# A change to a kernel

A Trainium2 kernel in raw Bass. Each change is traced through the code before it is run; then its result is given, and at the end why.

## The inputs

From the reference program:

~~~python
D_MODEL = 1024
BATCH = 1
SEQ = 1024
DEPTH = 2
DEC_BATCH = 8
DEC_SEQ = 4
PAST_LEN = 512
PAGE_SIZE = 128
HEAD_DIM = 128
N_MIXERS = 2
DIL_GROUPS = ((128, 1), (512, 4), (2048, 16))
N_GROUPS = len(DIL_GROUPS)
HEADS_PER_GROUP = 4
N_HEADS_A = N_GROUPS * HEADS_PER_GROUP
WIDTH_A_QKV = N_HEADS_A * HEAD_DIM
WIDTH_A_OUT = HEADS_PER_GROUP * HEAD_DIM
N_MEM = 256
MEM_HEADS = 4
WIDTH_MEM = MEM_HEADS * HEAD_DIM
N_HEADS_B = 8
WIDTH_B = N_HEADS_B * HEAD_DIM
CONV_W = 4
CHUNK = 64
BRANCH_A = WIDTH_A_OUT + WIDTH_MEM
BRANCH_B = WIDTH_B + WIDTH_MEM
IN_A = 3 * WIDTH_A_QKV + WIDTH_MEM + BRANCH_A
IN_B = 3 * WIDTH_B + 2 * N_HEADS_B + WIDTH_MEM + BRANCH_B
N_LAYERS_A = (DEPTH + 1) // 2
N_LAYERS_B = DEPTH // 2
N_BUCKETS = 32
MAX_EXACT = N_BUCKETS // 2
MAX_DIST = 2048
EPS = 1e-6
NEG = -1e30
SCALE = HEAD_DIM ** -0.5
kernel_name = 'dilated_swa_gated_delta_hybrid_step'
_drawn_inputs = setup_inputs
def setup_inputs(seed: int = 0) -> dict:
    key = jax.random.key(seed)
    ks = iter(jax.random.split(key, 32))
    def nrm(shape, scale):
        return jax.random.normal(next(ks), shape, jnp.float32) * scale
    def win(g):
        return (N_LAYERS_A, DEC_BATCH, min(DIL_GROUPS[g][0], PAST_LEN), HEADS_PER_GROUP, HEAD_DIM)
    mem_shape = (DEPTH, DEC_BATCH, N_MEM, MEM_HEADS, HEAD_DIM)
    dt = jnp.exp(jax.random.uniform(next(ks), (N_LAYERS_B, N_HEADS_B), jnp.float32,
                                    math.log(1e-3), math.log(1e-1)))
    return {
        'x_prompt': nrm((BATCH, SEQ, D_MODEL), 1.0),
        'x_sample': nrm((DEC_BATCH, DEC_SEQ, D_MODEL), 1.0),
        'cache_win_k0': nrm(win(0), 1.0),
        'cache_win_v0': nrm(win(0), 1.0),
        'cache_win_k1': nrm(win(1), 1.0),
        'cache_win_v1': nrm(win(1), 1.0),
        'cache_win_k2': nrm(win(2), 1.0),
        'cache_win_v2': nrm(win(2), 1.0),
        'state_conv': nrm((N_LAYERS_B, DEC_BATCH, CONV_W - 1, 3 * WIDTH_B), 1.0),
        'state_delta': nrm((N_LAYERS_B, DEC_BATCH, N_HEADS_B, HEAD_DIM, HEAD_DIM), 0.1),
        'cache_mem_k': nrm(mem_shape, 1.0),
        'cache_mem_v': nrm(mem_shape, 1.0),
        'mem_prompt': nrm((BATCH, N_MEM, D_MODEL), 1.0),
        'norm_w': 1.0 + nrm((DEPTH, D_MODEL), 0.02),
        'final_norm_w': 1.0 + nrm((D_MODEL,), 0.02),
        'rel_bias': nrm((N_BUCKETS, N_HEADS_A), 0.5),
        'w_in_a': nrm((N_LAYERS_A, D_MODEL, IN_A), D_MODEL ** -0.5),
        'w_out_a': nrm((N_LAYERS_A, BRANCH_A, D_MODEL), BRANCH_A ** -0.5),
        'w_in_b': nrm((N_LAYERS_B, D_MODEL, IN_B), D_MODEL ** -0.5),
        'conv_w': nrm((N_LAYERS_B, CONV_W, 3 * WIDTH_B), CONV_W ** -0.5),
        'a_log': jnp.log(jax.random.uniform(next(ks), (N_LAYERS_B, N_HEADS_B), jnp.float32, 1.0, 16.0)),
        'dt_bias': jnp.log(jnp.expm1(dt)),
        'o_norm_w': 1.0 + nrm((N_LAYERS_B, HEAD_DIM), 0.02),
        'w_out_b': nrm((N_LAYERS_B, BRANCH_B, D_MODEL), BRANCH_B ** -0.5),
        'w_mem_kv': nrm((DEPTH, D_MODEL, 2 * WIDTH_MEM), D_MODEL ** -0.5),
    }
def setup_inputs(seed=0):
    import zlib
    import numpy as np
    out = dict(_drawn_inputs(seed))
    spreads = {}
    factors = {}
    for name, (base, spread) in spreads.items():
        noise = np.random.default_rng([zlib.crc32(name.encode()), seed]).standard_normal(out[name].shape)
        drawn = base * np.exp(spread * noise) if base else spread * noise
        out[name] = jnp.asarray(drawn.astype(out[name].dtype))
    for name, factor in factors.items():
        out[name] = (out[name] * factor).astype(out[name].dtype)
    return out
~~~

## The kernel

This version passes the check below. Parts that the changes do not touch are left out, as marked.

~~~python
import math
from contextlib import ExitStack
import numpy as np
import concourse.bass as bass
from concourse import mybir
from concourse.alu_op_type import AluOpType as ALU
F32 = mybir.dt.float32
ACT = mybir.ActivationFunctionType
AX = mybir.AxisListType.X
P = 128
D = 1024
KD = D // P
# ... lines 13 to 16 left out
TOK = SEQ + NS
E = 128
H = 4
# ... lines 20 to 22 left out
HB = 8
WB = HB * E
NMEM = 256
# ... lines 26 to 29 left out
SCALE = E ** -0.5
# ... lines 31 to 85 left out
def after(eng, sem, value):
    if not isinstance(value, int) or value > 0:
        eng.wait_ge(sem, value)
# ... lines 89 to 108 left out
def build(nc, ins, outs):
# ... lines 110 to 121 left out
    sb = nc.alloc_sbuf_tensor("arena", [P, size], F32)
# ... lines 123 to 156 left out
    M_BLOCKS = [(0, 0), (0, 1), (0, 2), (0, 3), (1, 0), (1, 1), (1, 2), (2, 0), (2, 1), (1, 3), (3, 0), (3, 1),
                (2, 2), (2, 3), (3, 2), (3, 3)]
    M_AT = {x: n for n, x in enumerate(M_BLOCKS)}
# ... lines 160 to 172 left out
    mkT = take(2 * H, NMEM)
# ... lines 174 to 183 left out
    bank = [nc.alloc_psum_tensor(f"bank{i}", [P, 512], F32) for i in range(8)]
# ... lines 185 to 249 left out
    (eps_set, id_in, w_in, sq, root, normed, tr, ev_a, ev_v, mem_ev, mem_tr, mem_tev, rel_in, rel_set, tab_mm) = (
        sem(f"in_{n}") for n in ("eps_set", "ident", "w_in", "sq", "root", "normed", "tr", "ev_a", "ev_v", "mem_read",
# ... lines 252 to 313 left out
    def _(pe):
        def turn(b):
            pe.wait_ge(mem_ev, b + 1)
            after(pe, mem_tev, b)
            src = mkT[:, b, :] if b < 4 else vT_m[:, b % 2]
# ... lines 319 to 322 left out
        def tile(n):
            r, x = rows_in(n), TILES.index(n)
            if n < XT:
                pe.wait_ge(normed, n + 1)
# ... lines 327 to 365 left out
    def _(act):
# ... lines 367 to 374 left out
        for kind, n in FRONT:
# ... lines 376 to 383 left out
            elif kind == "block":
# ... lines 385 to 389 left out
                dst = mkT[:, n, :] if n < 4 else vT_m[:, n % 2]
                nc.scalar.copy(dst, bank[4 + n % 2][:, 0:NMEM]).then_inc(mem_ev, 1)
    @block.vector
    def _(dve):
        own = Chain(nc, dve, "in_dve")
        def norm(n):
# ... lines 396 to 400 left out
            nc.vector.scalar_tensor_tensor(out=xs[0:r, n], in0=xs[0:r, n], scalar=stat[0:r, 32 + n:33 + n],
                                           in1=wb[0:r], op0=ALU.mult, op1=ALU.mult).then_inc(normed, 1)
# ... lines 403 to 519 left out
    m1_ev, m1_tr, m1_tev = (sem(f"mem1_{n}") for n in ("read", "turned", "turned_read"))
    (pj_done, pj_read, sc_done, sc_read, mx_done, p_done, p_norm, t_done, t_read, pv_done, o_read,
     og_out, og_in, comb_w, comb_e, comb_o) = (sem(n) for n in (
         "piece_done", "piece_read", "scores_done", "scores_read", "max_done", "probs_done", "probs_normed",
         "turned", "turned_read", "values_done", "values_read",
# ... lines 525 to 584 left out
    def _(pe):
        def piece(s, j, ks=range(KD)):
            i, part_ = j // 3, j % 3
            b = 3 * s + i
            if ks[0] == 0:
                if part_ == 0:
                    ring.wait(pe, B0 + b)
                after(pe, pj_read, 3 * b + part_ - 2)
            for k in ks:
                m = nc.tensor.matmul(bank[part_][:, 0:PART], ring.slots[:, (B0 + b) % RING, k, :],
                                     part_in(k, part_), start=k == 0, stop=k == KD - 1)
            if ks[-1] == KD - 1:
                m.then_inc(pj_done if part_ < 2 else ring.used, 1)
        def beside(s, parts):
            if s + 1 < NSTAGE:
                for j, k in parts:
                    piece(s + 1, j, (k,))
# ... lines 602 to 608 left out
        def mem_turn(b):
            pe.wait_ge(m1_ev, b + 1)
            after(pe, m1_tev, b)
            src = mkT[:, H + b, :] if b < 4 else vT_m[:, b % 2]
# ... lines 613 to 620 left out
        def scores(s, u):
            g, x = s % 4, unit(s, u)
            q = permuted(qkv[:, s % 2, 0], g if g < 3 else 0, u)
            after(pe, sc_read, x - 1)
            if g == 3:
                k, c = mkT[:, s // 4, :], 0
            elif wide(g, u):
                c = 0
                o = (u - 1) * P if g == 0 else 2 * P * (u % 4)
                k = qkv[:, s % 2, 1, o:o + 2 * P]
            else:
                c, k = P, permuted(qkv[:, s % 2, 1], g, u)
            nc.tensor.matmul(sB[x % 2][:, c:256], q, k, start=True, stop=True).then_inc(sc_done, 1)
        def turn_probs(s, u):
            g, x, h = s % 4, unit(s, u), s // 4
            e = EBASE[g] + 56 * h + ENT[g] - (8 if g < 3 else 12) + u
            if g == 3:
                pe.wait_ge(p_norm, 8 * h + u + 1)
            else:
                pe.wait_ge(p_done, x + 1)
            cs = (0, 1) if wide(g, u) else (1,)
            turn(e, [(c, pr[:, x % 2, c * P:(c + 1) * P]) for c in cs])
        def values(s, u):
            g, x, h = s % 4, unit(s, u), s // 4
            e = EBASE[g] + 56 * h + ENT[g] - (8 if g < 3 else 12) + u
            cs = (0, 1) if wide(g, u) else (1,)
            pe.wait_ge(t_read, e + 1)
            after(pe, o_read, x)
            for c in cs:
                w = pT[:, x % 2, c * P:(c + 1) * P]
                if g == 3:
                    m = nc.tensor.matmul(oB[:, 0:P], mv[:, c, h * E:(h + 1) * E], w,
                                         start=c == cs[0], stop=c == 1)
                else:
                    m = nc.tensor.matmul(oB[:, 0:P], w, vtok[:, kprev(g, u) if c == 0 else u, :],
                                         start=c == cs[0], stop=c == 1)
            m.then_inc(pv_done, 1)
# ... lines 658 to 673 left out
        piece(0, 0)
        last_mem_turn()
        for j in range(1, 9):
            piece(0, j)
        pe.wait_ge(mem_tev, NMB)
        pe.wait_ge(tab_row, 9)
        piece(1, 0)
        for s in range(NSTAGE):
            h, g = s // 4, s % 4
            pe.wait_ge(pj_read, 9 * (s + 1))
            if g < 3:
                e = EBASE[g] + 56 * h
                for t in range(4):
                    beside(s, PARTS[max(t - 2, 0):max(t - 1, 0)])
                    turn(e + t, [(c, permuted(qkv[:, s % 2, 2], g, 2 * t + c)) for c in range(2)])
                for t, us in enumerate(((6, 7), (4, 5)) if g == 0 else ((4, 5), (6, 7)) if g == 1 else
                                       ((0, 1), (2, 3), (4, 5), (6, 7))):
                    beside(s, PARTS[t + 2:t + 3])
                    turn(e + 4 + t, [(c, permuted(qkv[:, s % 2, 1], g, us[c])) for c in range(2)])
            for u in range(8):
                scores(s, u)
                if u:
                    turn_probs(s, u - 1)
                beside(s, parts_beside(g, u))
                if s == NSTAGE - 1:
                    mem_block(u)
                if u:
                    values(s, u - 1)
                if u and s == NSTAGE - 1:
                    mem_turn(u - 1)
            turn_probs(s, 7)
            if s + 2 < NSTAGE:
                piece(s + 2, 0, range(KD - 4 if g == 3 else KD))
            if s == NSTAGE - 1:
                mem_turn(7)
            values(s, 7)
            if g == 3:
                pe.wait_ge(comb_o, h + 1)
                for t in range(4):
                    turn(EBASE[3] + 56 * h + 8 + t, [(c, ocomb[:, 2 * t + c, :]) for c in range(2)])
                    if s + 2 < NSTAGE:
                        piece(s + 2, 0, (KD - 4 + t,))
# ... lines 716 to 718 left out
    def _(act):
        def piece(s, j):
# ... lines 721 to 758 left out
        for j in range(9):
            piece(0, j)
        for s in range(NSTAGE):
            more = s + 1 < NSTAGE
            if more:
                piece(s + 1, 0)
            for u in range(8):
# ... lines 766 to 771 left out
                if more:
                    for j in ended_beside(s % 4, u):
                        piece(s + 1, j)
                else:
# ... lines 776 to 778 left out
                    nc.scalar.copy(mkT[:, H + u, :] if u < 4 else vT_m[:, u % 2], bank[u % 2][:, 0:NMEM]
                                   ).then_inc(m1_ev, 1)
    @block.vector
    def _(dve):
        own = Chain(nc, dve, "dve_a")
        def turned(e, dst, w=256, lo=0):
            dve.wait_ge(t_done, e + 1)
            nc.vector.tensor_copy(dst, tB[e % 2][:, lo:lo + w]).then_inc(t_read, 1)
        def top(s, u):
            g, x, h = s % 4, unit(s, u), s // 4
            c = 0 if wide(g, u) else P
            dve.wait_ge(sc_done, x + 1)
            after(dve, p_done, x - 1)
            if g == 3:
                i = nc.vector.tensor_scalar(sS[:, x % 2, :], sB[x % 2][:, 0:256], SCALE, None, ALU.mult)
            else:
                bias = b2[:, h, :] if g == 2 else b01[:, g * H + h, c:256]
                i = nc.vector.scalar_tensor_tensor(out=sS[:, x % 2, c:256], in0=sB[x % 2][:, c:256], scalar=SCALE,
                                                   in1=bias, op0=ALU.mult, op1=ALU.add)
            i.then_inc(sc_read, 1)
            dve.wait_ge(sc_read, x + 1)
            nm = stat[:, u:u + 1] if g == 3 else (ow if g else og[0])[:, u, E:E + 1]
            nc.vector.reduce_max(nm, sS[:, x % 2, c:256], axis=AX, negate=True).then_inc(mx_done, 1)
        def normed(s, u):
            g, x, h = s % 4, unit(s, u), s // 4
            if g == 3:
                dve.wait_ge(p_done, x + 1)
                own(nc.vector.reciprocal(stat[:, 16 + u:17 + u], stat[:, 8 + u:9 + u]))
                nc.vector.tensor_scalar(pr[:, x % 2, :], pr[:, x % 2, :], stat[:, 16 + u:17 + u], None,
                                        ALU.mult).then_inc(p_norm, 1)
        def probs_turned(s, u):
# ... lines 810 to 812 left out
            turned(e, pT[:, x % 2, c:256], 256 - c, c)
        def outputs(s, u):
            g, x, h = s % 4, unit(s, u), s // 4
            dve.wait_ge(pv_done, x + 1)
            if g == 3:
                i = nc.vector.tensor_tensor(brT[:, H + h, u * P:(u + 1) * P], oB[:, 0:P],
                                            qkv[:, s % 2, 2, u * P:(u + 1) * P], ALU.mult)
            else:
                i = nc.vector.tensor_copy((ow if g else og[0])[:, u, 0:E], oB[:, 0:P])
            i.then_inc(o_read, 1)
# ... lines 823 to 846 left out
        for s in range(NSTAGE):
            h, g = s // 4, s % 4
            e = EBASE[g] + 56 * h
            if g < 3:
                after(dve, kv_out, 16 * (8 * h + (0, 2, 4)[g]))
                for t in range(4):
                    turned(e + t, vtok[:, 2 * t:2 * t + 2, :])
                for t, u in enumerate(((6, 4) if g == 0 else (4, 6) if g == 1 else (0, 2, 4, 6))):
                    turned(e + 4 + t, ktok[:, u:u + 2, :])
# ... lines 856 to 866 left out
            for u in range(8):
                top(s, u)
                if u:
                    probs_turned(s, u - 1)
                normed(s, u)
                if u:
                    outputs(s, u - 1)
# ... lines 874 to 880 left out
            outputs(s, 7)
# ... lines 882 to 888 left out
    def _(pool):
        own = Chain(nc, pool, "pool_a")
        pool.wait_ge(normed, NT + 1)
# ... lines 892 to 926 left out
    kT = mkT[:, 0:H, :].rearrange("p a b -> p (a b)").rearrange("p (n c) -> p n c", c=512)
# ... lines 928 to 944 left out
    (zz, qz, ktd, nsd, nev, std, ssr, smx, sexp, sn, ptv, vd, oc, ob) = (
        sem(f"wa_{n}") for n in ("zeroed", "queries_spread", "turned", "new_scores", "new_read", "scores", "scores_read",
                                 "max", "exp", "softmax", "probs_spread", "values", "sums_copied", "sample_out"))
    (w_in, yd, yds, ya, sq, root, nm, tr, eva, evv, spd, spr) = (sem(f"wa_{n}") for n in (
        "norm_w_in", "y_done", "sample_y_done", "y_added", "squared", "root", "normed", "x_turned", "read_act", "read_dve",
# ... lines 950 to 1028 left out
    def _(pe):
# ... lines 1030 to 1033 left out
        def scores(a, i):
            w = turns[("key", a, i)]
            g = SETS[a][0][tiles[a][i][1]][1]
            pe.wait_ge(krd[w % 2], w // 2 + 1)
            if i == in_set[a][g][0] and (a, g) != (0, 0):
                pe.wait_ge(qz, 1 if not a else 2 + g)
            if (a, i) == (1, 0):
                pe.wait_ge(ssr, 1)
            for h in range(H):
                x = nc.tensor.matmul(bank[BS][h * NS:(h + 1) * NS, g * P:(g + 1) * P], own_rows(a, i, h),
                                     kT[:, w % 2, h * P:(h + 1) * P],
                                     start=i == in_set[a][g][0], stop=i == in_set[a][g][-1])
            x.then_inc(std, 1)
        def turn_probs(a):
            pe.wait_ge(sn, a + 1)
            for part_ in range(2 - a):
                o = turn_bank(("probs", a, part_))
                n = 4 if not part_ and not a else 2
                for k in range(n):
                    x = nc.tensor.transpose(o[:, k * P:(k + 1) * P], S_a[a][:, 4 * part_ + k, :], ident)
                x.then_inc(ktd, 1)
# ... lines 1055 to 1059 left out
        def values(a, i):
            b = bank[BS if a else BV]
            j = NTL[0] + NTL[1] + nth[(a, i)]
            cache_in(j)
            if not i:
                pe.wait_ge(ptv, (6, 8)[a])
                pe.wait_ge(ssr, a + 1)
                if not a:
                    for g in range(3):
                        nc.tensor.matmul(b[:, 0:P], pn[g], vn[g], start=g == 0, stop=False)
            for h in range(H):
                x = nc.tensor.matmul(b[h * NS:(h + 1) * NS, 0:P], own_rows(a, i, h), tile_cols(j, h),
                                     start=a == 1 and i == 0, stop=i == NTL[a] - 1)
            x.then_inc(vd, 1)
        def sample_step(t):
# ... lines 1075 to 1092 left out
            elif kind == "probs":
                turn_probs(a)
            elif kind == "val":
                values(a, i)
# ... lines 1097 to 1159 left out
        while t < LAST:
# ... lines 1161 to 1167 left out
            for x in both:
                if kind_at(x) == "key":
                    scores(*steps[x][1:])
# ... lines 1171 to 1228 left out
    def _(dve):
# ... lines 1230 to 1241 left out
        def normed(n):
            r = rows(n)
            dve.wait_ge(root, n + 1)
            own(nc.vector.reciprocal(stat[0:r, 32 + n:33 + n], stat[0:r, 16 + n:17 + n]))
            if not n:
                dve.wait_ge(w_in, 16)
                dve.wait_ge(mem_out, 64)
            after(dve, tr, 2 * (n - 1))
            nc.vector.scalar_tensor_tensor(out=xo[0:r, n % 2], in0=xs[0:r, n % 2], scalar=stat[0:r, 32 + n:33 + n],
                                           in1=wb[0:r], op0=ALU.mult, op1=ALU.mult).then_inc(nm, 1)
# ... lines 1252 to 1258 left out
        def row_max(a):
# ... lines 1260 to 1262 left out
            if a:
                nc.vector.tensor_scalar(S_a[1], v(bank[BS]), SCALE, None, ALU.mult).then_inc(ssr, 1)
            else:
                dve.wait_ge(nsd, 1)
                own(nc.vector.scalar_tensor_tensor(out=S_a[0][:, 0:6:2, :], in0=v(bank[BS]), scalar=SCALE,
                                                   in1=bias_s[:, 0:6:2, :], op0=ALU.mult, op1=ALU.add))
                nc.vector.scalar_tensor_tensor(out=S_a[0][:, 1:6:2, :], in0=v(bank[BV]), scalar=SCALE,
                                               in1=bias_s[:, 1:6:2, :], op0=ALU.mult, op1=ALU.add).then_inc(ssr, 1)
            dve.wait_ge(ssr, a + 1)
            nc.vector.reduce_max(sm_[:, a, 0:1], S_a[a].rearrange("p a b -> p (a b)"), axis=AX, negate=True
# ... lines 1273 to 1308 left out
        for t in range(LAST):
# ... lines 1310 to 1342 left out
            if u == U_NORM:
                normed(S_ROW)
# ... lines 1345 to 1348 left out
            if event(t, NM_AT) is not None:
                normed(event(t, NM_AT))
# ... lines 1351 to 1353 left out
        normed(LAST_ROW)
# ... lines 1355 to 1368 left out
    X = [None] + [sb_row.rearrange("p (c e) -> p c e", e=32) for sb_row in
# ... lines 1370 to 1377 left out
    S = take(2, P)
# ... lines 1379 to 1384 left out
    MQ, ZM = (rbase + 16100, rbase + TOK), (rbase + 16100 + TOK, rbase + 3 * TOK)
    assert at[0] <= MQ[0]
    mq_of = lambda s: sb[:, MQ[s % 2]:MQ[s % 2] + TOK]
# ... lines 1388 to 1390 left out
    kdec = mkT[:, 0:H, :].rearrange("p a b -> p (a b)").rearrange("p (c e) -> p c e", e=P)
# ... lines 1392 to 1401 left out
    gpd, gpr, gmm, gev, ge, gm2, cmm, cvi = (sem(f"gate_{n}") for n in (
        "parts", "parts_read", "mm", "read", "act", "sums", "conv_turned", "conv_in"))
    GR = ((0, 4), (4, 8))
    NPB = 9
    NWB = 5
    NG_ = 2 * HB
# ... lines 1408 to 1427 left out
    for G in range(NG_ + 1):
        for s in SLOTS:
            if G < NG_:
                work += [(G, n) for n in p_names(s)]
            if s == AT_SS and G + 1 < NG_:
# ... lines 1433 to 1437 left out
    work.append((NG_ - 1, "ot"))
# ... lines 1439 to 1444 left out
    (pd, pr_, wk, rd_act, rd_dve, cvd, sild, sqd, hdv, hda, exd, mt0, onm, sqo, fac, tails, sqrt_o, cstep, xzero,
     cvs, spread) = (
        sem(f"b_{n}") for n in (
            "piece_done", "piece_read", "work_done", "work_read_act", "work_read_dve", "convolved", "silu_done",
            "squares_done", "head_dve", "head_act", "exps", "inverse_begun", "outputs_normed", "out_squares",
            "out_factors", "conv_tails", "out_roots", "conv_steps", "buffers_zeroed", "samples_convolved",
# ... lines 1451 to 1473 left out
    PER_HEAD = NPB * KD
    IN_B = 12
    units = [(h, j, k) for h in range(HB) for j in range(NPB) for k in range(KD)]
    units += [(HB, j, k) for j in range(IN_B) for k in range(KD)]
    AHEAD = 24
    NORM_AT = 64
    slots = [[(1, 2)] * 4 + [(1, 1)] * 12] * (NG_ - 3) + [[(1, 2)] * 4 + [(0, 1)] * 8 + [(0, 0)] * 4]
# ... lines 1481 to 1486 left out
    def units_at(G, s, half=None):
# ... lines 1488 to 1516 left out
    def _(pe):
        def unit(h, j, k):
            i, part_ = PIECES[j] if h < HB else (j // 3, j % 3)
            b = 3 * h + i
            if k == 0:
                if part_ == 0:
                    ring.wait(pe, B1 + b)
                if h or j >= 2 * NEARLY:
                    pe.wait_ge(pr_, NPB * h + j - 2)
# ... lines 1526 to 1529 left out
        def conv_turned():
            pe.wait_ge(gate_in, 96)
            nc.tensor.transpose(bank[3][:, 288:384], wrow, ident[0:96, 0:96])
            for b in range(24):
                c = 24 * b if b < 12 else 224 + 24 * (b - 12)
                m = nc.tensor.transpose(bank[3 + b // 12][:, c:c + 24], crow[:, b * P:(b + 1) * P],
                                        ident[0:24, 0:24])
            m.then_inc(cmm, 1)
        def gate_parts():
            pe.wait_ge(pr_, NEARLY)
# ... lines 1540 to 1585 left out
        def outputs(g):
            pe.wait_ge(onm, g + 1)
            to(g, "ot", [(o_sb[:, c, :], None) for c in range(*GR[g % 2])])
# ... lines 1589 to 1660 left out
        conv_turned()
# ... lines 1662 to 1674 left out
        for G in range(NG_ + 1):
            for s in SLOTS:
                if G < NG_:
                    matrix_step(G, s)
                if s == AT_SS and G + 1 < NG_:
                    norms(G + 1)
                if s == AT_OT and G > 1:
                    outputs(G - 2)
# ... lines 1683 to 1688 left out
        outputs(NG_ - 1)
    @block.scalar
    def _(act):
        def gate_piece(j):
# ... lines 1693 to 1697 left out
            if i == 2 and part_ == 0:
                act.wait_ge(cvd, 3 * NG_)
# ... lines 1700 to 1702 left out
            dst = zo_of(0, i - 2) if i > 1 else zm_of(0) if i else mq_of(0)
# ... lines 1704 to 1707 left out
            m.then_inc(pr_, 1)
        def piece(h, j):
            if h == HB:
                return gate_piece(j)
            i, part_ = PIECES[j]
            if part_ == 0 and h:
                act.wait_ge(cvd, 3 * (2 * h - 1) + i + 1)
                act.wait_ge(tails, 3 * (h - 1) + i + 1)
            if part_ < 2:
                early = not h and j < NEARLY
                if not early:
                    act.wait_ge(pd, 6 * h + j + 1 - NEARLY)
                nc.scalar.copy(xpad[:, i, 3 + part_ * PART:3 + (part_ + 1) * PART],
                               bank[EARLY + j if early else j % 3][:, 0:PART]).then_inc(pr_, 1)
            else:
                act.wait_ge(ring.used, B1 + 3 * h + i + 1)
                nc.scalar.copy(xpad[:, i, 3 + 2 * PART:3 + SEQ], bank[j % 3][:, 0:TAIL])
                nc.scalar.copy(xpad_s[:, i, :].rearrange("p (b w) -> p b w", w=7)[:, :, 3:7],
                               bank[j % 3][:, TAIL:PART].rearrange("p (b t) -> p b t", t=DT)).then_inc(pr_, 1)
# ... lines 1727 to 1742 left out
        def out_roots(g):
            w = hd[:, g // 2 % 2, SO, slice(*GR[g % 2])]
            act.wait_ge(sqo, 4 * (g + 1))
            nc.scalar.activation(w, w, ACT.Sqrt, scale=1.0 / E, bias=epsc).then_inc(sqrt_o, 1)
# ... lines 1747 to 1760 left out
                b = left(act, g, f"tr{c}")
                nc.scalar.copy(vn[:, c % 2, :], b[:, 0:P]).then_inc(rd_act, 1)
            elif x == "c":
                if not cl:
                    act.wait_ge(hdv, 3 * g + 3)
                readout(act, g, f"av{c}")
                nc.scalar.activation(junk_s, o_sb[:, c, :], ACT.Square, scale=w[:, RQ, c:c + 1],
                                     accum_out=w[:, SO, c:c + 1]).then_inc(sqo, 1)
        for j in range(NEARLY):
            piece(0, j)
        act.wait_ge(gate_in, 96)
        nc.scalar.activation(ad[:, 0, :], ad[:, 0, :], ACT.Exp)
        act.wait_ge(gpd, 2)
        act.wait_ge(gpr, 1)
        nc.scalar.copy(gate_rows[1], bank[6][:, 0:384]).then_inc(gpr, 1)
        act.wait_ge(gev, 1)
        nc.scalar.activation(gt[2], gt[1], ACT.Exp, scale=-1.0).then_inc(ge, 1)
        act.wait_ge(ge, 1)
        nc.scalar.activation(gt[3], gt[2], ACT.Ln, bias=1.0).then_inc(ge, 1)
        for j in range(NEARLY, 4):
            piece(0, j)
        act.wait_ge(gev, 3)
        nc.scalar.activation(beta, lbeta, ACT.Exp)
        nc.scalar.activation(eg, gc, ACT.Exp)
        nc.scalar.activation(egl, gl, ACT.Exp)
        nc.scalar.activation(eglu, eglu, ACT.Exp)
        nc.scalar.activation(ekd, ekd, ACT.Exp).then_inc(ge, 1)
        silu(0, 0)
        silu(0, 1)
        for j in range(4, NPB):
            piece(0, j)
        act.wait_ge(ge, 3)
        norm_roots(0)
        norm_logs(0)
        silu(0, 2)
        for i in range(3):
            silu(1, i)
        for u in ended(units[PER_HEAD:PER_HEAD + AHEAD]):
            piece(*u)
        for G in range(NG_ + 1):
            for s in SLOTS:
                if G < NG_:
                    if s == 0:
                        exps(G, "rl", LT, 0)
                    elif s == 1:
                        exps(G, "ra", AT, GR[G % 2][0])
                    elif s == 3:
                        b = left(act, G, "m")
                        nc.scalar.copy(flat(Md), b[:, 0:P]).then_inc(rd_act, 1)
                if s == AT_ROOTS:
                    if G > 1:
                        out_roots(G - 2)
                    if G + 1 < NG_:
# ... lines 1814 to 1826 stand in the diff
        stepped = [0]
        def conv(g, i, w):
            h, gr = g // 2, g % 2
            if w:
                after(dve, cstep, stepped[0])
            else:
                dve.wait_ge(pr_, NPB * h + (2 * i + 2 if gr == 0 else 7 + i))
            cw = cwT[:, w, i * HB + h:i * HB + h + 1]
            src = xpad[:, i, gr * 512 + w:gr * 512 + w + 512]
            dst = qkvT[:, h % 2, i, gr * 512:(gr + 1) * 512]
            if w == 0:
                x = nc.vector.tensor_scalar(dst, src, cw, None, ALU.mult)
            else:
                x = nc.vector.scalar_tensor_tensor(out=dst, in0=src, scalar=cw, in1=dst, op0=ALU.mult, op1=ALU.add)
            if w == CW - 1:
                x.then_inc(cvd, 1)
            else:
                stepped[0] += 1
                x.then_inc(cstep, 1)
        wide4 = lambda v: v.unsqueeze(1).to_broadcast([P, 4, P])
        bk = lambda b: b[:, :].rearrange("p (c i) -> p c i", i=P)
        group = lambda g: (g // 2, slice(*GR[g % 2]))
        def norm_inverses(g):
            h, cs = group(g)
            w = hd[:, h % 2, RQ:RQ + 2, cs]
            readout(dve, g, "ss")
            nc.vector.reciprocal(w, w).then_inc(hdv, 1)
        def factors(g):
            h, cs = group(g)
            w = hd[:, h % 2, :, cs]
            f = lambda v: hcols(v, h)[:, cs]
            dve.wait_ge(hda, g + 1)
            dve.wait_ge(hdv, 3 * g + 1)
            own(nc.vector.tensor_tensor(w[:, BI, :], w[:, LK, :], f(gc), ALU.subtract))
            own(nc.vector.tensor_tensor(w[:, RW, :], w[:, LK, :], f(gc), ALU.add))
            nc.vector.tensor_tensor(w[:, RW, :], w[:, RW, :], f(lbeta), ALU.add).then_inc(hdv, 1)
            own(nc.vector.tensor_tensor(w[:, KD_, :], w[:, RK, :], f(ekd), ALU.mult))
            own(nc.vector.tensor_tensor(w[:, NC_, :], w[:, RK, :], f(beta), ALU.mult))
            own(nc.vector.scalar_tensor_tensor(out=w[:, NC_, :], in0=w[:, NC_, :], scalar=-1.0, in1=f(eg),
                                               op0=ALU.mult, op1=ALU.mult))
            nc.vector.tensor_scalar(w[:, RQ, :], w[:, RQ, :], SCALE, None, ALU.mult).then_inc(hdv, 1)
        def out_factors(g):
            h, cs = group(g)
            w = hd[:, h % 2, :, cs]
            dve.wait_ge(sqrt_o, g + 1)
            own(nc.vector.reciprocal(w[:, SO, :], w[:, SO, :]))
            nc.vector.tensor_tensor(w[:, SO, :], w[:, SO, :], w[:, RQ, :], ALU.mult).then_inc(fac, 1)
        def outputs(g):
            b = left(dve, g, "ot")
            nc.vector.tensor_scalar(brT[:, g // 2, g % 2 * 512:(g % 2 + 1) * 512], b[:, :], onw, None,
                                    ALU.mult).then_inc(rd_dve, 1)
        def matrix_step(G, s):
# ... lines 1879 to 1974 left out
        def gates():
# ... lines 1976 to 1991 left out
            for src, dst in ((0, lbeta), (HB, g_)):
# ... lines 1993 to 1996 left out
                own(nc.vector.reduce_sum(dst[:, 64:66], sel[:, 0:2, :], axis=AX))
# ... lines 1998 to 2020 left out
        for G in range(NG_ + 1):
            for s in SLOTS:
                if G < NG_:
                    matrix_step(G, s)
                if s == AT_OT and G > 1:
                    outputs(G - 2)
                if G and s in RSLOT:
                    chunk_step(G - 1, s)
                if s == AT_INV:
                    if G > 1:
                        out_factors(G - 2)
                    if G + 1 < NG_:
                        norm_inverses(G + 1)
                if s == AT_FACTORS and G + 1 < NG_:
                    factors(G + 1)
                if G + 2 < NG_ and s in conv_at[G % 2]:
                    conv(G + 2, *conv_at[G % 2][s])
        out_factors(NG_ - 1)
        outputs(NG_ - 1)
    @block.gpsimd
    def _(pool):
# ... lines 2042 to 2045 left out
        def samples(h, i):
# ... lines 2047 to 2049 left out
            pool.wait_ge(pr_, NPB * h + 7 + i)
# ... lines 2051 to 2096 left out
        for G in range(NG_ + 1):
            more = G % 2 and G + 2 < NG_
# ... lines 2099 to 2102 left out
                scale_outputs(G - 2)
            if more:
                samples((G + 1) // 2, 2)
            if G + 2 < NG_:
                squares(G + 2)
            if G < NG_:
                spread_diagonals(G)
        scale_outputs(NG_ - 1)
    at[0] = rbase
    take(8, TOK)
    sS2, pr2, pT2 = take(2, 256), take(2, 256), take(2, 256)
    conv_rows = take(24, P)[0:27]
    st2 = take(24)
    assert at[0] <= rbase + 13200
    offset = lambda n: rbase + n
    WO_B = [offset(13200), offset(13200 + D), offset(4 * TOK), offset(5 * TOK), mkT_at, mkT_at + 2048,
            offset(9984), offset(9984 + D), offset(9984 + 2 * D), MQ[0], ZM[0], mkT_at + 1024]
    wo_b = lambda k: sb[:, WO_B[k]:WO_B[k] + D]
    (p2, pr2d, sc2, scr2, mx2, ex2, nm2, tn2, tr2, pv2, or2, zo2, nct, ncr) = (sem(f"m_{n}") for n in (
        "piece_done", "piece_read", "scores", "scores_read", "max", "exp", "normed", "turned", "turned_read",
        "values", "values_read", "gated", "conv_turned", "conv_read"))
    nco = stored["conv"]
    NP2 = 3 * len(M_BLOCKS)
    FIRST_M, LAST_M = IN_B + 3, 2
    beside = lambda x: range(FIRST_M + x * (NP2 - FIRST_M - LAST_M) // (8 * H),
                             FIRST_M + (x + 1) * (NP2 - FIRST_M - LAST_M) // (8 * H))
    queries_read = lambda s: 3 * (M_AT[(s, 1)] + 1) - IN_B
    @block.sync
    def _(sp):
        def w_load(ks):
            for k in ks:
                sp.dma_start(wo_b(k), w_out_b[0][k * P:(k + 1) * P]).then_inc(w_out_in[1], 16)
        readout(sp, NG_ - 1, "ot")
        w_load(range(6))
        sp.wait_ge(ncr, 6)
        sp.dma_start(p_conv[0, 0].rearrange("w (b p) -> w b p", p=P), conv_rows[0:3]).then_inc(nco, 16)
        sp.dma_start(s_conv[0].rearrange("b w (k p) -> (b w) k p", p=P), conv_rows[3:27]).then_inc(nco, 16)
        ring.load(sp, B2 + 11)
        sp.wait_ge(nco, 32)
        w_load(range(6, 9))
        ring.load(sp, B2 + 15)
        sp.wait_ge(or2, 8 * (H - 1))
        w_load(range(9, 11))
        ring.load(sp, B2 + 16)
    @block.tensor
    def _(pe):
        def piece(j):
            b, part_ = j // 3, j % 3
            if part_ == 0:
                ring.wait(pe, B2 + b)
            pe.wait_ge(pr_ if j < IN_B + 3 else pr2d, j - 2 + NPB * HB if j < IN_B + 3 else j - 2 - IN_B)
            for k in range(KD):
# ... lines 2155 to 2176 stand in the diff
                readout(pe, NG_ - 1, "ot")
            after(pe, ncr, t - 1)
            for b in range(4):
# ... lines 2180 to 2204 stand in the diff
            b, part_ = j // 3, j % 3
            s, i = M_BLOCKS[b]
            if part_ < 2:
                act.wait_ge(p2, 2 * (b - IN_B // 3) + part_ + 1)
            else:
                act.wait_ge(ring.used, B2 + b + 1)
            n = PART if part_ < 2 else TAIL
            cs = slice(part_ * PART, part_ * PART + n)
            if i == 0:
                if part_ == 0:
                    after(act, or2, 8 * (s - 1))
                dst, dst_s = mq_of(s)[:, cs], qms[:, s * NS:(s + 1) * NS]
            elif i == 1:
                dst, dst_s = zm_of(s)[:, cs], zs[:, HB + s, :]
            else:
                if part_ == 0:
                    after(act, zo2, 2 * (s - 2) + i - 1)
                dst, dst_s = zo_of(s, i - 2)[:, cs], zs[:, 2 * s + i - 2, :]
            f = ACT.Silu if i else ACT.Copy
            m = nc.scalar.activation(dst, bank[part_][:, 0:n], f)
# ... lines 2225 to 2231 stand in the diff
                x = 8 * s + u
                act.wait_ge(mx2, x + 1)
# ... lines 2234 to 2239 stand in the diff
            piece(j)
# ... lines 2241 to 2247 stand in the diff
        def normed(s, u):
            x = 8 * s + u
            dve.wait_ge(ex2, x + 1)
            own(nc.vector.reciprocal(st2[:, 16 + u:17 + u], st2[:, 8 + u:9 + u]))
            nc.vector.tensor_scalar(pr2[:, x % 2, :], pr2[:, x % 2, :], st2[:, 16 + u:17 + u], None,
                                    ALU.mult).then_inc(nm2, 1)
        def turned(s, u):
            x = 8 * s + u
            dve.wait_ge(tn2, x + 1)
            nc.vector.tensor_copy(pT2[:, x % 2, :], bank[5 + x % 2][:, 0:256]).then_inc(tr2, 1)
        def outputs(s, u):
            x = 8 * s + u
# ... lines 2260 to 2282 stand in the diff
        copy_cache(pool, cv0, sv0, 128, DT)
        readout(pool, NG_ - 1, "ot")
        for s in range(H):
            for i in range(2):
                after(pool, pr2d, 3 * (M_AT[(s, 2 + i)] + 1) - IN_B)
                v = brT[:, 2 * s + i, 0:SEQ]
                nc.gpsimd.tensor_tensor(v, v, zo_of(s, i)[:, 0:SEQ], ALU.mult).then_inc(zo2, 1)
    def x1_of(n):
        return x1[n * P:min((n + 1) * P, TOK)]
    NB2, NC = 12, 7
    ORDER_B = (0, 1, 2, 3, 4, 5, 6, 8, 9, 10, 7, 11)
    at[0] = rbase + TOK
    snew = take(2, 4, P)
    assert at[0] <= rbase + 2 * TOK
    at[0] = rbase + 3 * TOK
    vex = take(2, 4, P)
    at[0] = rbase + 6 * TOK
    Zd_words = [sb[:, o:o + NB * P] for o in (rbase, rbase + 2 * TOK)] + [take(NB * P), take(NB * P)]
    stq = take(3, 4, P)
    assert at[0] <= WO_B[6]
    at[0] = mkT_at + 3 * 1024
    sq = take(2, 256)
    kdec_s, vb_s = take(2, P), take(2, P)
    assert at[0] <= qs_at
    at[0] = ZM[0] + TOK
    MTs = take(2, P)
    sw, sm_ = take(2, 10), take(4)
    at[0] = hT_at
    xs, wb, junk = take(2, D), take(D), take(D)
    Zm = [take(NB, P), take(NB, P)]
    LTs, ATs, Ms, Xs, rs, vns, os_, t1s, KSr = (take(2, P) for _ in range(9))
    assert at[0] <= hT_at + KD * TOK
    kc = ring_words[:, 0:NC * 512].rearrange("p (n c) -> p n c", c=512)
    osum = ring_words[:, NC * 512:NC * 512 + P]
    S_m = ring_words[:, NC * 512 + P:NC * 512 + 3 * P].rearrange("p (n c) -> p n c", c=P)
    kT = sb[:, qs_at:qs_at + 1024].rearrange("p (n c) -> p n c", c=512)
    Zd = [[Zd_words[2 * i + t].rearrange("p (n c) -> p n c", c=P) for t in range(2)] for i in range(2)]
    NQ = 2 * NB
    NK = 2 * NB
    steps = [("ss", 0), ("kv", 0), ("kk", 0)] + [("key", i) for i in range(3)] + [("rows", 0)]
    steps += [("key", i) for i in range(3, 8)] + [("m", 0)] + [("key", i) for i in range(8, 11)] + [("x", 0)]
    steps += [("key", i) for i in range(11, 14)] + [("z", 0)] + [("key", i) for i in range(14, 16)]
    steps += [("ks", j) for j in range(NQ)] + [("probs", 0), ("tr", 0)] + [("val", i) for i in range(3)] + [("av", 0)]
    for j in range(NQ):
        steps += [("val", j + 3)] if j + 3 < NK else []
        steps += [("up", j)]
    steps += [("sum", 0), ("dout", 0)]
    turns = {}
    for s in steps:
        if s[0] in ("ss", "key", "probs", "sum"):
            turns[s] = len(turns)
    SMAX, SEXP, SNORM = ("ks", 1), ("ks", 4), ("ks", 7)
    tile_of = list(range(NT - 1)) + [NT, NT - 1]
    rows = lambda o: NS if tile_of[o] == NT else P
    per_tile = 2 * NB2
    NUNIT = per_tile * NT
    SAMPLE_AT = per_tile * (NT - 1)
# ... lines 2340 to 2345 left out
    (zz, zd, qz, qd, ktd, std, ssr, smx, sexp, sn, ptv, vd, oc, ob) = (
        sem(f"wb_{n}") for n in ("zeroed", "deltas_zeroed", "queries_spread", "deltas_spread", "turned", "scores", "scores_read", "max",
                                 "exp", "softmax", "probs_spread", "values", "sums_copied", "sample_out"))
    (w_in, yd, ya, sq_x, root, nm, spd, spr) = (sem(f"wb_{n}") for n in (
        "norm_w_in", "y_done", "y_added", "squared", "root", "normed", "sample_parts", "sample_parts_read"))
# ... lines 2351 to 2366 left out
    def _(sp):
# ... lines 2368 to 2395 left out
        sp.wait_ge(or2, 8 * H)
# ... lines 2397 to 2414 left out
    def _(pool):
# ... lines 2416 to 2425 left out
        pool.wait_ge(pr2d, NP2 - IN_B)
# ... lines 2427 to 2445 left out
    def _(pe):
# ... lines 2447 to 2450 left out
        def scores(i):
            w = turns[("key", i)]
            g = i // NB
            pe.wait_ge(krd[w % 2], w // 2 + 1)
            if i % NB == 0:
                pe.wait_ge(qz, g + 1)
            for h in range(H):
                x = nc.tensor.matmul(bank[BS][h * NS:(h + 1) * NS, g * P:(g + 1) * P],
                                     Zm[g][:, i % NB, h * NS:(h + 1) * NS], kT[:, w % 2, h * P:(h + 1) * P],
                                     start=i % NB == 0, stop=i % NB == NB - 1)
            x.then_inc(std, 1)
# ... lines 2462 to 2553 left out
        def unit(u):
            o, half, j = u // per_tile, u // NB2 % 2, u % NB2
            k = ORDER_B[j]
            if not u:
                pe.wait_ge(w_ready, 16 * (NB2 - 1))
                pe.wait_ge(zo2, 2 * H - 1)
                pe.wait_ge(or2, 8 * (H - 1))
                pe.wait_ge(pr2d, NP2 - IN_B - 2)
            if u == NB2 - 2:
                pe.wait_ge(zo2, 2 * H)
            if u == NB2 - 1:
                pe.wait_ge(w_out_late, 16)
                pe.wait_ge(or2, 8 * H)
# ... lines 2567 to 2618 left out
        pe.wait_ge(or2, 8 * H)
        pe.wait_ge(pr2d, NP2 - IN_B)
        kind_at = lambda t: steps[t][0] if t < len(steps) else None
        t = 0
        while t < LAST:
# ... lines 2624 to 2630 left out
            for x in both:
                if kind_at(x) == "key":
                    scores(steps[x][1])
# ... lines 2634 to 2695 left out
    def _(dve):
# ... lines 2697 to 2707 left out
        def normed(o):
            r = rows(o)
            dve.wait_ge(root, o + 1)
            own(nc.vector.reciprocal(stat[0:r, 32 + o:33 + o], stat[0:r, 16 + o:17 + o]))
            if not o:
                dve.wait_ge(w_in, 16)
            nc.vector.scalar_tensor_tensor(out=xs[0:r, o % 2], in0=xs[0:r, o % 2], scalar=stat[0:r, 32 + o:33 + o],
                                           in1=wb[0:r], op0=ALU.mult, op1=ALU.mult).then_inc(nm, 1)
# ... lines 2716 to 2737 left out
        for t in range(LAST):
# ... lines 2739 to 2746 left out
            elif s == ("key", 2):
# ... lines 2748 to 2756 left out
                own(nc.vector.tensor_scalar(sw[:, :, 0:1], sw[:, :, 0:1], SCALE, None, ALU.mult))
# ... lines 2758 to 2777 left out
            elif s == SMAX:
                dve.wait_ge(std, NK)
                own(nc.vector.tensor_scalar(S_m, bank[BS][:, 0:256].rearrange("p (g c) -> p g c", c=P), SCALE, None,
                                            ALU.mult))
                nc.vector.reduce_max(sm_[:, 0:1], S_m.rearrange("p a b -> p (a b)"), axis=AX, negate=True
# ... lines 2783 to 2830 left out
            for u in units_at(t):
# ... lines 2832 to 2834 left out
                if u % per_tile == 2 and u > 2 and u <= SAMPLE_AT + 2:
                    normed(u // per_tile - 1)
# ... lines 2837 to 2839 left out
                if u == SAMPLE_AT + 8:
                    normed(NT - 1)
        add(NT, 1)
        normed(NT)
# ... lines 2844 to 2867 left out
~~~

## The check

Each version is built for the chip and then run in the instruction-level simulator with its race detector on. The run must end, and the outputs must be finite and agree with the reference within bounds. A version can fail by a data race, a semaphore race, a deadlock, NaN or inf, wrong values, a read of memory that it has not written, or a refusal by the build. The simulator fills memory that was never written with NaN and refuses most reads of bytes that still belong to an earlier tile.

## Change 1, to the kernel above

~~~diff
--- before.py
+++ after.py
@@ -1814,13 +1814,14 @@
                         norm_roots(G + 1)
                 if G and s in RSLOT:
                     chunk_step(G - 1, s)
+                if G == NG_ and s == 15:
+                    out_roots(NG_ - 1)
                 for u in ended(units_at(G, s)):
                     piece(*u)
                 if s == AT_LOGS and G + 1 < NG_:
                     norm_logs(G + 1)
                 if G + 2 < NG_ and s in silu_at[G % 2]:
                     silu(G + 2, silu_at[G % 2][s])
-        out_roots(NG_ - 1)
     @block.vector
     def _(dve):
         own = Chain(nc, dve, "b_dve")
@@ -2155,22 +2156,30 @@
                 m = nc.tensor.matmul(bank[part_][:, 0:PART], ring.slots[:, (B2 + b) % RING, k, :],
                                      part_in(k, part_), start=k == 0, stop=k == KD - 1)
             m.then_inc(p2 if part_ < 2 else ring.used, 1)
-        def turn_probs(s, u):
-            x = 8 * s + u
+        def turn_probs(x):
             pe.wait_ge(nm2, x + 1)
             after(pe, tr2, x - 1)
             for c in range(2):
                 m = nc.tensor.transpose(bank[5 + x % 2][:, c * P:(c + 1) * P], pr2[:, x % 2, c * P:(c + 1) * P], ident)
             m.then_inc(tn2, 1)
-        def values(s, u):
-            x = 8 * s + u
+        def values(x):
+            s = x // 8
             pe.wait_ge(tr2, x + 1)
             after(pe, or2, x)
             for c in range(2):
                 m = nc.tensor.matmul(bank[7][:, 0:P], mv[:, 2 + c, s * E:(s + 1) * E], pT2[:, x % 2, c * P:(c + 1) * P],
                                      start=c == 0, stop=c == 1)
             m.then_inc(pv2, 1)
+        def scores(x):
+            s, u = x // 8, x % 8
+            if not u:
+                after(pe, pr2d, queries_read(s))
+            after(pe, scr2, x - 1)
+            nc.tensor.matmul(bank[3 + x % 2][:, 0:256], mq_of(s)[:, u * P:(u + 1) * P], mkT[:, H + s, :],
+                             start=True, stop=True).then_inc(sc2, 1)
         for t in range(6):
+            if t == 4:
+                scores(0)
             if t % 2 == 0:
                 piece(IN_B + t // 2)
             if not t:
@@ -2180,25 +2189,18 @@
                 m = nc.tensor.transpose(bank[5 + t % 2][0:27, b * P:(b + 1) * P], nconv[:, 4 * t + b, :], ident)
             m.then_inc(nct, 1)
         pe.wait_ge(ncr, 6)
-        for s in range(H):
-            after(pe, pr2d, queries_read(s))
-            for u in range(8):
-                x = 8 * s + u
-                after(pe, scr2, x - 1)
-                nc.tensor.matmul(bank[3 + x % 2][:, 0:256], mq_of(s)[:, u * P:(u + 1) * P], mkT[:, H + s, :],
-                                 start=True, stop=True).then_inc(sc2, 1)
-                if u:
-                    turn_probs(s, u - 1)
-                for j in beside(x):
-                    piece(j)
-                if u:
-                    values(s, u - 1)
-            if s + 1 == H:
-                piece(NP2 - 2)
-            turn_probs(s, 7)
-            if s + 1 == H:
-                piece(NP2 - 1)
-            values(s, 7)
+        for x in range(8 * H):
+            if x:
+                scores(x)
+                turn_probs(x - 1)
+            for j in beside(x):
+                piece(j)
+            if x:
+                values(x - 1)
+        piece(NP2 - 2)
+        turn_probs(8 * H - 1)
+        piece(NP2 - 1)
+        values(8 * H - 1)
     @block.scalar
     def _(act):
         def piece(j):
@@ -2225,7 +2227,7 @@
             if part_ == 2:
                 m = nc.scalar.activation(dst_s, bank[2][:, TAIL:PART], f)
             m.then_inc(pr2d, 1)
-        for j in range(IN_B, FIRST_M):
+        for j in range(IN_B, FIRST_M - 1):
             piece(j)
         for s in range(H):
             for u in range(8):
@@ -2234,6 +2236,8 @@
                 after(act, pv2, x - 1)
                 nc.scalar.activation(pr2[:, x % 2, :], sS2[:, x % 2, :], ACT.Exp, bias=st2[:, u:u + 1],
                                      accum_out=st2[:, 8 + u:9 + u]).then_inc(ex2, 1)
+                if not x:
+                    piece(FIRST_M - 1)
                 for j in beside(x):
                     piece(j)
         for j in range(NP2 - LAST_M, NP2):
@@ -2241,7 +2245,7 @@
     @block.vector
     def _(dve):
         own = Chain(nc, dve, "m_dve")
-        for t in range(6):
+        def conv_turned(t):
             dve.wait_ge(nct, t + 1)
             nc.vector.tensor_copy(conv_rows[:, 4 * t:4 * t + 4, :].rearrange("p a b -> p (a b)"),
                                   bank[5 + t % 2][0:27, :]).then_inc(ncr, 1)
@@ -2260,23 +2264,28 @@
             dve.wait_ge(pv2, x + 1)
             nc.vector.tensor_tensor(brT[:, HB + s, u * P:(u + 1) * P], bank[7][:, 0:P],
                                     zm_of(s)[:, u * P:(u + 1) * P], ALU.mult).then_inc(or2, 1)
-        for s in range(H):
-            after(dve, pr2d, queries_read(s))
-            for u in range(8):
-                x = 8 * s + u
-                dve.wait_ge(sc2, x + 1)
-                after(dve, ex2, x - 1)
-                nc.vector.tensor_scalar(sS2[:, x % 2, :], bank[3 + x % 2][:, 0:256], SCALE, None,
-                                        ALU.mult).then_inc(scr2, 1)
-                dve.wait_ge(scr2, x + 1)
-                nc.vector.reduce_max(st2[:, u:u + 1], sS2[:, x % 2, :], axis=AX, negate=True).then_inc(mx2, 1)
-                if u:
-                    turned(s, u - 1)
-                normed(s, u)
-                if u:
-                    outputs(s, u - 1)
-            turned(s, 7)
-            outputs(s, 7)
+        def top(x):
+            if x % 8 == 0:
+                after(dve, pr2d, queries_read(x // 8))
+            dve.wait_ge(sc2, x + 1)
+            after(dve, ex2, x - 1)
+            nc.vector.tensor_scalar(sS2[:, x % 2, :], bank[3 + x % 2][:, 0:256], SCALE, None,
+                                    ALU.mult).then_inc(scr2, 1)
+            dve.wait_ge(scr2, x + 1)
+            nc.vector.reduce_max(st2[:, x % 8:x % 8 + 1], sS2[:, x % 2, :], axis=AX, negate=True).then_inc(mx2, 1)
+        for t in range(4):
+            conv_turned(t)
+        top(0)
+        normed(0, 0)
+        for t in range(4, 6):
+            conv_turned(t)
+        for x in range(1, 8 * H):
+            top(x)
+            turned((x - 1) // 8, (x - 1) % 8)
+            normed(x // 8, x % 8)
+            outputs((x - 1) // 8, (x - 1) % 8)
+        turned(H - 1, 7)
+        outputs(H - 1, 7)
     @block.gpsimd
     def _(pool):
         copy_cache(pool, ck0, sk0, 128, DT)
~~~

### Trace

1. The diff, hunk by hunk.
 - ACT, section B: `out_roots(NG_ - 1)` moves from after the loop to `G == NG_ and s == 15`, ahead of that slot's `piece` calls. Touches `hd`, `sqo`, `sqrt_o`.
 - PE: `turn_probs` and `values` take a flat x. `scores(x)` is new, and `scores(0)` is issued at t == 4. Touches banks 3 to 7, `sc2`, `scr2`, `pr2d`, `mq_of`, `mkT`.
 - PE loop: one flat loop over x = 0..31, where scores(8s) now precedes the previous s's last turn_probs and values.
 - ACT: the first loop stops at piece 13, and piece 14 follows the Exp of x = 0.
 - DVE: `conv_turned` becomes a function, with top(0) and normed(0,0) between t = 3 and t = 4. A flat loop follows: top(x), turned(x-1), normed(x), outputs(x-1).

2. `out_roots(15)` waits `act.wait_ge(sqo, 4 * (g + 1))`, which is 64. Those increments are ACT's own squares in chunk_step, so all of group 15's must be issued by slot 15. The printed order has `chunk_step(G - 1, s)` before the new call, but the table of recurrence slots and `SLOTS` are left out. Pieces after it in the slot do not write `hd[..SO..]`. What is printed shows no conflict. The hidden slot table leaves this partly open.

3. Does scores(0) at t == 4 have its data? It reads `mq_of(0)[:, 0:128]`, written by ACT's gate pieces 0..2. `queries_read(0)` = 3*(1+1)-12 = -6, so there is no wait of its own. PE has already issued pieces 12 and 13, with `pe.wait_ge(pr_, ...)` at 10+72 = 82 and 83. ACT's pieces are in order, so 75 would cover block 0. `mkT[:, H, :]` is the old layer-1 key tile; the loads printed write mkT_at to +1024 and +2048 onward, and H rows start at +1024. That operand is intact.

4. Is bank 3 free then? At t == 0 PE executes `readout(pe, NG_ - 1, "ot")`. That read needs the final outputs, which need out_roots, which needs all squares, so the earlier readers of the recurrence are behind it. Transposes at t = 4, 5 use banks 5 and 6, and piece 14 uses bank 2. No bank is shared with DVE's read of bank 3. scores(2) reuses bank 3 under `after(pe, scr2, 1)`.

5. The early sS2[0] and pr2[0] writes now overlap in time with PE transposes of `nconv[:, 16:24]`. The placement of `nconv` is left out, so whether those words overlap cannot be settled here. conv_rows and st2 are separate takes from sS2, pr2 and pT2.

6. Start-up waits. PE: piece 12, nct 1 and 2, piece 13, ncr >= 1, nct = 3, ncr >= 2, nct = 4, then scores(0) gives sc2 = 1, piece 14, `after(pe, ncr, 3)`, nct = 5, then ncr >= 4, nct = 6. DVE: four copies make ncr = 4, top(0) meets sc2 = 1 and gives mx2 = 1, then normed(0,0) needs ex2 = 1. ACT: pieces 12 and 13 need p2 = 1, 2; Exp(0) gives ex2 = 1; piece 14 needs `ring.used` from a PE matmul already issued. DVE continues to ncr = 6. The front runs through.

7. Flat loop sizes. `beside(x)` runs from 15 + 31x//32 to 15 + 31(x+1)//32. x = 0 is empty; x = 1 gives {15}; x = 7 gives 15 + 217//32 = 21 to 15 + 248//32 = 22, so {21}; x = 31 gives {45}. Pieces 46 and 47 follow. First trip x = 1: PE scores(1), turn_probs(0) on nm2 >= 1, piece 15 on pr2d >= 1, values(0) on tr2 >= 1. ACT: Exp(1), then piece 15 with p2 >= 2*(5-4)+1 = 3, met. DVE: top(1), turned(0), normed(0,1) on ex2 >= 2, outputs(0). This trip closes.

8. Middle trip at the head boundary, x = 7 to 8. PE's scores(8) waits pr2d >= queries_read(1) = 3*(5+1)-12 = 6, which is pieces 12..17. ACT reads piece 17 at x = 3, so PE passes. DVE's top(8) has the same wait, plus sc2 >= 9 and ex2 >= 7, and passes.

9. What does ACT do after Exp(7)? It makes ex2 = 8 and calls piece(21). There b = 7 and M_BLOCKS[7] = (2, 0), so s = 2, i = 0, part_ = 0. The lines are `act.wait_ge(p2, 2 * (b - IN_B // 3) + part_ + 1)` = 7, and `after(act, or2, 8 * (s - 1))`, so or2 >= 8. The p2 wait is met: pieces 12,13,15,16,18,19,21 give 7. The or2 wait protects MQ[0], shared by heads 0 and 2.

10. Who raises or2 to 8? Only `outputs` increments it, once per x, so the eighth is outputs(0, 7). In the old DVE code, `turned(s, 7)` and `outputs(s, 7)` came before the next head's top, needing only nm2 = 8, tn2 = 8 and pv2 = 8. In the new code outputs(0, 7) sits in trip x = 8 after `normed(x // 8, x % 8)`. normed(1, 0) starts with `dve.wait_ge(ex2, x + 1)`, which is ex2 >= 9.

11. ex2 = 9 comes from Exp(8) on ACT, which is behind piece 21 in ACT's stream. Thus ACT waits for or2 >= 8, holding back Exp(8); DVE waits for ex2 >= 9, holding back outputs(0, 7). PE can still complete scores(8), turn_probs(7), perhaps piece 22 and values(7), but none of these increments or2 or ex2. The Trainium skill (Architecture — The Big Picture) says each engine has its own instruction stream and meets the others only through semaphores, and its PSUM page says the ScalarE and VectorE queues are strict FIFO, so no later instruction can pass the blocked one. The cycle is closed on every schedule.

12. The remaining places. Head 3: block (3, 0) is index 10, piece 30, read by ACT at x = 16 after Exp(16), with or2 >= 16. DVE's normed(16) needs ex2 = 17, already given, so outputs(15) runs; no cycle there. The Pool's zo2 waits use pr2d only, and SP's w_load(9, 11) waits or2 >= 24, so neither raises the two stuck counts.

13. Weighing: the nconv placement and the slot table are unseen and only possible faults. The cycle between ACT's piece 21 (or2 >= 8) and DVE's normed(1, 0) (ex2 >= 9) follows from printed lines and holds on every schedule. The forecast is that the run stops at x = 8, with ACT and DVE waiting on each other and the other engines starving behind them.

Verdict before the run: it deadlocks (chance of passing: 3 in 100).

### Result

The version failed with a data race.

~~~text
RaceCondition: Single-core race (core 0)
READ(arena) without proper synchronization with prior op WRITE(arena) which is Activation instruction #999, but this READ is only synchronized with Activation instructions through #998.
Prior Instruction I-16800 : ACT Activation wait:S[b_piece_done]>=53 out=[dt.float32@arena_set+36066:[[52900, 128], [1, 352]]] in=[dt.float32@bank1_set:[[512, 128], [1, 352]], 0, 1, 0] func=ActivationFunctionType.Silu  update:S[b_piece_read]++1
Current Instruction I-20835 :  PL TensorTensor out=[dt.float32@arena_set+11296:[[52900, 128], [1, 1024]]] in=[dt.float32@arena_set+11296:[[52900, 128], [1, 1024]], dt.float32@arena_set+35714:[[52900, 128], [1, 1024]]] op=AluOpType.mult  update:S[m_gated]++1
~~~

## Trying a fix

The current instruction is Pool's `m_gated` product, which reads the 1024 words from `arena` 35714. The prior one is the `Silu` write of a section-B gate piece: 352 words at 36066, from `bank1`, `b_piece_done` >= 53, raising `pr_`. For s = 0, the `pr2d` targets 3*3-12 = -3 and 3*4-12 = 0 give no wait, so only `readout(pool, NG_ - 1, "ot")` orders Pool. The change moved `out_roots(NG_ - 1)` ahead of slot 15's pieces; #998 is likely that root and #999 such a piece. Pool needs all gate pieces: `pr_` = 9*8+12 = 84. A Pool wait keeps the early roots. PE's scores already wait 82 and 83; DVE follows `ex2`. Separately, steps 9 to 11 of the trace hold, so head boundaries need `outputs` before `normed`.

~~~diff
--- before.py
+++ after.py
@@ -2283,6 +2283,9 @@
             top(x)
             turned((x - 1) // 8, (x - 1) % 8)
-            normed(x // 8, x % 8)
+            if x % 8:
+                normed(x // 8, x % 8)
             outputs((x - 1) // 8, (x - 1) % 8)
+            if x % 8 == 0:
+                normed(x // 8, x % 8)
         turned(H - 1, 7)
         outputs(H - 1, 7)
@@ -2292,4 +2295,5 @@
         copy_cache(pool, cv0, sv0, 128, DT)
         readout(pool, NG_ - 1, "ot")
+        pool.wait_ge(pr_, NPB * HB + IN_B)
         for s in range(H):
             for i in range(2):
~~~

`pr_` reaches 84 without help from Pool's gated products, so the new wait ends and covers every gate write. At x = 8, `values(7)` needs `nm2` and `tr2` of 8 and PE's piece 22 needs `pr2d` >= 8, all reachable before ACT's piece 21, so `outputs(0, 7)` frees it. Head 3 is alike. The unseen places of `nconv` and the hidden slot table remain the main risk. Chance of passing: 80 in 100.

The patched version passed the check.

The pass confirms Pool's wait and the new DVE order together; no run tested either hunk alone, nor the patched version on a chip. It cures the fault and keeps the change, with a little extra order: 81 would cover the first product. "head boundaries need `outputs` before `normed`" holds only at x = 8. "Head 3 is alike" is false: piece 30 follows Exp(16), so `outputs(1, 7)` was never trapped.

## Why change 1 failed

A wait covers only what its signaller had finished or had itself waited for. Before the change `out_roots(NG_ - 1)` stood behind ACT's whole loop, so `sqrt_o`, passed on through `out_factors`, `outputs` and the "ot" readout, vouched for every gate piece.

A chip could be harmed: the Trainium skill's big-picture page says engines synchronize only through semaphores, so Pool could multiply by unwritten gate values.

Second rule: no wait may stand ahead of the signal that its own producer is waiting for.

The trace in hindsight. Step 2 asked whether the moved `out_roots` clashed in `hd`, and never asked who used `sqrt_o` as proof that ACT had finished the pieces before it. Following `out_factors`, `outputs` and `readout(pool, NG_ - 1, "ot")` would have shown the lost order.

Step 12 said that the Pool's zo2 waits use `pr2d` only, without computing them for s = 0, although step 3 had done the same arithmetic for `queries_read(0)`.

The cycle in steps 9 to 11 recounts correctly, but the failing run stopped earlier, at Pool's read, so no run showed it. Step 13 staked the forecast on this later fault.

To carry over. When an instruction that signals a semaphore is moved earlier on its queue, list the instructions it no longer follows, and check every engine downstream of that signal for reads of their results, computing waits of the `after` kind that may be zero or negative.
